# A change to a kernel

A Trainium2 kernel in raw Bass. Each change is traced through the code before it is run; then its result is given, and at the end why.

## The inputs

From the reference program:

~~~python
D_MODEL = 1024
BATCH = 1
SEQ = 512
DEPTH = 2
N_CONV_LAYERS = DEPTH // 2
N_ATTN_LAYERS = DEPTH - N_CONV_LAYERS
CONV_WIDTH = 3
HEAD_DIM = 64
N_HEADS = D_MODEL // HEAD_DIM
BRANCHES = ((128, 1), (512, 4), (2048, 16))
N_BRANCHES = len(BRANCHES)
Q_WIDTH = N_BRANCHES * N_HEADS * HEAD_DIM
D_FF = -(-8 * D_MODEL // (3 * 256)) * 256
ROPE_THETA = 10000.0
RMS_EPS = 1e-6
NEG_INF = -1e30
DEPTH_2 = 1
D_MIX = D_MODEL
N_Q_HEADS = 8
N_KV_HEADS = 2
Q_PER_KV = N_Q_HEADS // N_KV_HEADS
D_ATTN = N_Q_HEADS * HEAD_DIM
D_CONV = D_MIX - D_ATTN
CONV_WIDTH_2 = 31
WINDOW = 128
BLOCK = 128
N_BUCKETS = 32
MAX_EXACT = N_BUCKETS // 2
MAX_DISTANCE = 128
D_FF_2 = int(math.ceil(8 * D_MODEL / 3 / 256) * 256)
EPS = 1e-6
D_Q = N_Q_HEADS * HEAD_DIM
D_KV = N_KV_HEADS * HEAD_DIM
D_IN = D_Q + 2 * D_KV + 2 * D_CONV
_drawn_inputs = setup_inputs
def setup_inputs(seed=0):
    out = dict(first_inputs(seed))
    for name, value in second_inputs(seed + 1).items():
        if name != "x":
            out[name + "_2"] = value
    return out
def setup_inputs(seed=0):
    import zlib
    import numpy as np
    out = dict(_drawn_inputs(seed))
    spreads = {}
    factors = {'ffn_post_g_2': 3.055, 'conv_dw_b_2': 3.68, 'conv_ln_b_2': 7.568, 'attn_sinks_2': 8.0}
    for name, (base, spread) in spreads.items():
        noise = np.random.default_rng([zlib.crc32(name.encode()), seed]).standard_normal(out[name].shape)
        drawn = base * np.exp(spread * noise) if base else spread * noise
        out[name] = __import__('jax').numpy.asarray(drawn.astype(out[name].dtype))
    for name, factor in factors.items():
        out[name] = (out[name] * factor).astype(out[name].dtype)
    return out
~~~

## The kernel

This version passes the check below. Parts that the changes do not touch are left out, as marked.

~~~python
import itertools
import math
from contextlib import ExitStack
import numpy as np
import concourse.bass as bass
from concourse import mybir
F32 = mybir.dt.float32
F32R = mybir.dt.float32r
BF16 = mybir.dt.bfloat16
I32 = mybir.dt.int32
ACT = mybir.ActivationFunctionType
ALU = mybir.AluOpType
AX = mybir.AxisListType
P = 128
S = 512
D = 1024
KC = D // P
D_FF = 2816
FC = D_FF // P
# ... lines 20 to 24 left out
TAPS2 = 31
C2 = 512
CB = C2 // P
PE_BLOCK = CB - 1
PE_TAPS = [16, 15]
# ... lines 30 to 36 stand in the diff
CONV_OUT = CONV_IN + 12
FFN_A = CONV_OUT + 4
DOWN_A = FFN_A + FC
QKV = DOWN_A + FC // 2
ATT_OUT = QKV + 4 * GROUP
FFN_B = ATT_OUT + 4
# ... lines 43 to 48 left out
FFN_C = OUT2B + 2
DOWN_C = FFN_C + FC
UNITS = DOWN_C + FC // 2
EV_GROUP = 8
EV_CONV, EV_FFN_A = 0, 12
EV_QKV = EV_FFN_A + FC
EV_FFN_B = EV_QKV + 4 * EV_GROUP
EV_IN2 = EV_FFN_B + FC
EV_FFN_C = EV_IN2 + 7
G_MIX_PRE, G_MIX_POST, G_FFN_PRE, G_FFN_POST = 0, 16, 32, 48
# ... lines 59 to 67 left out
SINK = LNB + CB
# ... lines 69 to 74 stand in the diff
    def __init__(self, eng, sem):
        self.eng, self.sem, self.n, self.i, self.per = eng, sem, 0, None, 0
    def mark(self, ins):
        ins.then_inc(self.sem, 1)
        self.n += 1
# ... lines 80 to 82 left out
    def wait(self, back=0):
        self.eng.wait_ge(self.sem, self.value(back))
    def link(self, ins):
        self.mark(ins)
        self.wait()
    def enter(self, i, per):
        self.i, self.per, self.start = i, per, self.n
# ... lines 90 to 93 left out
def run(i, per, v):
    return v if i is None else per * i + v
# ... lines 96 to 114 left out
FILL_B = 22
# ... lines 116 to 121 left out
def program(nc, x_t, pos, w_all, par, par2, masks, ident_c, zr_c, rel, onehot, skew, out_t):
    ctx = ExitStack()
    with ctx:
        cursor = [-(-nc.sbuf_base // 32) * 32]
        def sb(name, shape, dt=F32, at=None):
            size = int(np.prod(shape[1:])) * (2 if dt == BF16 else 4)
            if at is None:
                at = cursor[0]
                cursor[0] += -(-size // 32) * 32
            assert at + size <= nc.sbuf_usable_end, (name, at + size)
            return nc.alloc_sbuf_tensor_at(name, shape, dt, offset=at)
        def sem(name):
            return ctx.enter_context(nc.semaphore(name))
        h = sb("h", [P, KC, S])
        w_raw = [sb(f"w_raw{p}", [P, UNIT]) for p in range(2)]
        w_hi = [sb(f"w_hi{p}", [P, UNIT], F32R) for p in range(2)]
        w_lo = [sb(f"w_lo{p}", [P, UNIT], F32R) for p in range(2)]
        x_hi_at = cursor[0]
        x_hi = sb("x_hi", [P, KC, S], F32R)
        x_lo = sb("x_lo", [P, KC, S], F32R)
        part = sb("part", [P, KC, S], at=x_hi_at)
        region = cursor[0]
# ... lines 144 to 149 stand in the diff
        mix_lo = sb("mix_lo", [P, KC, S], F32R, at=region + 2 * K16)
        tail = region + 3 * K16
# ... lines 152 to 165 left out
        u2 = sb("u2", [P, CB, S + 32], at=u2_at)
# ... lines 167 to 171 left out
        work = sb("work", [P, 6, S])
        r_pre = sb("r_pre", [P, S])
# ... lines 174 to 176 left out
        mask_b = sb("mask_b", [P, 3 * P], BF16)
        ident = sb("ident", [P, P])
        ident_b = sb("ident_b", [P, P], BF16)
        zr = sb("zr", [P, P + 3])
        ones = sb("ones", [P, P])
        eps_t = sb("eps_t", [P, 1])
        r_col = sb("r_col", [P, 8])
        st = sb("st", [P, 96])
        ACC, TMP, RQ = 0, 3, 5
# ... lines 186 to 208 left out
        bank = [ctx.enter_context(nc.psum_tensor(f"bank{i}", [P, S], F32)) for i in range(8)]
        w_landed = [sem(f"w_landed{p}") for p in range(2)]
        w_rounded = sem("w_rounded")
        w_split = sem("w_split")
        unit_done = sem("unit_done")
        evac = sem("evac")
# ... lines 215 to 222 left out
        out_written = sem("out_written")
# ... lines 224 to 230 stand in the diff
        yr_ready = sem("yr_ready")
        h_ready = sem("h_ready")
        xhi_done = sem("xhi_done")
        x_ready = sem("x_ready")
        xsq_done = sem("xsq_done")
        xacc_done = sem("xacc_done")
        xstat_done = sem("xstat_done")
        xr_ready = sem("xr_ready")
        mixf_ready = sem("mixf_ready")
        mixhi_done = sem("mixhi_done")
        mix_ready = sem("mix_ready")
# ... lines 242 to 247 left out
        rcol_ps = sem("rcol_ps")
        rcol_ready = sem("rcol_ready")
# ... lines 250 to 287 left out
        part_saved = sem("part_saved")
# ... lines 289 to 305 left out
        PRE_GAIN = [G_MIX_PRE, G_FFN_PRE, None, G_FFN_PRE + KC, G2_MIX_PRE, G2_FFN_PRE]
# ... lines 307 to 315 left out
        def gain(col):
            return par_s[:, col:col + 1]
# ... lines 318 to 326 left out
        def _(sp):
# ... lines 328 to 337 left out
            sp.dma_start(onehot_s[0:33, :], onehot).then_inc(tables_loaded, 16)
            sp.dma_start(pos_i[:], pos.to_broadcast([P, S])).then_inc(tables_loaded, 16)
            with sp.Fori(1, UNITS // 2) as i:
                for p in range(2):
                    sp.wait_ge(w_split, 2 * i + (p - 1))
# ... lines 343 to 352 stand in the diff
            pool.memset(eps_t[:], EPS).then_inc(consts_ready, 1)
            pool.wait_ge(b_rowcopied, 1)
            for n in range(8):
                pool.wait_ge(unit_done, CONV_IN + 4 + n)
# ... lines 357 to 364 left out
        def _(act):
            order = SelfOrder(act, act_order)
# ... lines 367 to 379 stand in the diff
            def round_piece(u, n):
                if n == 0:
                    act.wait_ge(w_landed[u % 2], 16 * (u // 2))
                    act.wait_ge(unit_done, u - 1)
                round_parts(u, parts_of(u)[2 * n:2 * n + 2], n == 3)
# ... lines 385 to 418 stand in the diff
                    for m in range(2):
                        nc.scalar.activation(work[:, 2 + m, :], work[:, m, :], ACT.Silu).then_inc(silu_done, 1)
                    if not first:
                        round_unit(u0 + l + 2, i, 4)
                    for m in range(2):
                        act.wait_ge(fff_ready, run(i, 4, sil + l + m + 1))
                        c = l + m if i is None else 4 * i + (l + m)
                        nc.scalar.activation(ff_hi[:, c, :], work[:, 4 + m, :], ACT.Copy).then_inc(ffhi_done, 1)
                    round_unit(u0 + l + 3, i, 4)
                nc.scalar.preload_act_table(ACT.Silu)
                pair(0, first=True)
                with act.Fori(0, (FC - 2) // 4) as i:
# ... lines 431 to 436 stand in the diff
                for l in (8, 9):
                    if u0 + l + 2 < UNITS:
                        round_unit(u0 + l + 2)
            act.wait_ge(par_loaded, 16)
            act.wait_ge(consts_ready, 2)
            for n in range(PIECES):
                act.wait_ge(first_landed[n], 16 * 3)
                for p in range(2):
                    ins = nc.scalar.activation(w_hi[p][:, piece(n)], w_raw[p][:, piece(n)], ACT.Copy)
                    if n == PIECES - 1:
                        ins.then_inc(w_rounded, 1)
# ... lines 448 to 460 stand in the diff
                        act.wait_ge(mixf_ready, b + 1)
                        nc.scalar.activation(mix_hi[:, b, :], cg[:, m, :], ACT.Copy).then_inc(mixhi_done, 1)
                if l:
# ... lines 464 to 475 stand in the diff
                if name[0] == "S":
# ... lines 477 to 486 left out
                elif name == "V3":
                    for a in range(2):
# ... lines 489 to 493 left out
                        nc.scalar.activation(ln_l[o_rows, a, :], ln_l[o_rows, a, :], ACT.Exp,
                                             scale=-1.0).then_inc(at_rl, 1)
            def move_qk(group):
                act.wait_ge(rope_done, 6 * group + 6)
                for half in range(2):
                    for j in range(4):
# ... lines 500 to 506 stand in the diff
# ... lines 507 to 524 left out
            for n, (pair, names) in enumerate(GROUP_STEPS):
# ... lines 526 to 535 left out
                if fill and fill[0] == 0 and fill[2]:
# ... lines 537 to 539 left out
                    else:
                        act.wait_ge(unit_done, ATT_OUT + 2)
                    nc.scalar.activation(part[:, m, :], bank[2 + m % 2][:], ACT.Copy).then_inc(fill_saved, 1)
                    if m == KC - 1:
# ... lines 544 to 558 stand in the diff
                    for m in range(2):
                        act.wait_ge(evac, EV_IN2 + l + 1)
# ... lines 561 to 623 left out
            for b in range(CB):
                act.wait_ge(ln_scaled, b + 1)
                nc.scalar.activation(c2[:, b, :], c2[:, b, :], ACT.Silu, bias=par2_s[:, LNB + b:LNB + b + 1],
# ... lines 627 to 632 stand in the diff
            round_unit(OUT2B)
            for m in range(4):
                if m < 3:
                    act.wait_ge(pw_done, m + 1)
                else:
                    act.wait_ge(unit_done, PW2 + 1)
# ... lines 639 to 655 stand in the diff
                if n == 0:
# ... lines 657 to 733 stand in the diff
                n = 2 * ((l + 2) % 4)
                return bank[n], bank[n + 1]
            def ffn(u0, ev, t, sil):
                def pair(l, i=None, first=False):
                    dve.wait_ge(unit_done, run(i, 4, u0 + l + 1))
                    b = banks_of(l)
                    scaled(work[:, 0, :], b[0][:])
                    scaled(work[:, 1, :], b[1][:]).then_inc(evac, 1)
                    if not first:
                        rest_unit(u0 + l + 2, i, 4)
                    dve.wait_ge(unit_done, run(i, 4, u0 + l + 2))
                    b = banks_of(l + 1)
                    order.mark(scaled(work[:, 4, :], b[0][:]))
                    scaled(work[:, 5, :], b[1][:]).then_inc(evac, 1)
                    dve.wait_ge(silu_done, run(i, 4, sil + l + 2))
                    order.wait()
                    v.tensor_tensor(work[:, 4, :], work[:, 4, :], work[:, 2, :], ALU.mult).then_inc(fff_ready, 1)
                    dve.wait_ge(evac, run(i, 4, ev + l + 2))
                    v.tensor_tensor(work[:, 5, :], work[:, 5, :], work[:, 3, :], ALU.mult).then_inc(fff_ready, 1)
                    rest_unit(u0 + l + 3, i, 4)
                    for m in range(2):
                        dve.wait_ge(ffhi_done, run(i, 4, sil + l + m + 1))
                        c = l + m if i is None else 4 * i + (l + m)
                        v.tensor_tensor(ff_lo[:, c, :], work[:, 4 + m, :], ff_hi[:, c, :].bitcast(F32),
                                        ALU.subtract).then_inc(ff_ready, 1)
                dve.wait_ge(xr_ready, t + 1)
                pair(0, first=True)
                with dve.Fori(0, (FC - 2) // 4) as i:
                    order.enter(i, 2)
                    pair(2, i)
                    pair(4, i)
                order.leave((FC - 2) // 4)
            def down(u0):
                with dve.Fori(0, 4) as i:
# ... lines 768 to 773 stand in the diff
# ... lines 774 to 808 left out
            for l in range(12):
# ... lines 810 to 843 left out
                else:
# ... lines 845 to 854 left out
                    for m in range(2):
                        v.tensor_tensor(cg[:, m, :], cg[:, m, :], cv[:, m, :], ALU.mult).then_inc(mixf_ready, 1)
                    for m in range(2):
                        c = 2 * g3 + m
                        dve.wait_ge(mixhi_done, c + 1)
                        v.tensor_tensor(mix_lo[:, c, :], cg[:, m, :], mix_hi[:, c, :].bitcast(F32),
# ... lines 861 to 867 stand in the diff
            transition(1)
            ffn(FFN_A, EV_FFN_A, 1, 0)
            down(DOWN_A)
            transition(2)
# ... lines 872 to 884 stand in the diff
                    dve.wait_ge(rope_done, 6 * group + lam)
                v.scalar_tensor_tensor(turned[:, 0, :], b[0][:], f, cos_t[:], ALU.mult, ALU.mult)
# ... lines 887 to 984 left out
            for lam in range(GROUP):
                if lam < 7:
                    dve.wait_ge(unit_done, QKV + lam + 1)
                if lam < 6:
# ... lines 989 to 994 stand in the diff
                if lam == 7:
                    rest_unit(QKV + GROUP)
# ... lines 997 to 1024 left out
            for n, (pair, names) in enumerate(GROUP_STEPS):
# ... lines 1026 to 1037 left out
                elif fill and fill[0] == 1:
# ... lines 1039 to 1041 left out
                    else:
                        dve.wait_ge(unit_done, ATT_OUT + 3)
                    dve.wait_ge(fill_saved, m + 1)
# ... lines 1045 to 1050 stand in the diff
            transition(3)
# ... lines 1052 to 1058 stand in the diff
            dve.wait_ge(xr_ready, 5)
            early = [(tap, b) for tap in range(TAPS2) for b in range(2)]
# ... lines 1061 to 1064 left out
            def conv_taps(n):
                for tap, b in [taps.pop(0) for _ in range(min(n, len(taps)))]:
# ... lines 1067 to 1070 left out
                    else:
                        order.wait(1)
                        ins = v.scalar_tensor_tensor(c2[:, b, :], src, w, c2[:, b, :], ALU.mult, ALU.add)
# ... lines 1074 to 1079 stand in the diff
                        order.wait()
                    order.mark(scaled(work[:, 0, :], b[0][:]))
                    scaled(work[:, 1, :], b[1][:]).then_inc(evac, 1)
# ... lines 1083 to 1169 left out
            for m in range(4):
                dve.wait_ge(mixhi_done, 2 * KC + 4 + m + 1)
# ... lines 1172 to 1177 stand in the diff
            transition(6)
        @block.tensor
        def _(pe):
            mm = nc.tensor.matmul
            def products(out, w, hi, lo, start, stop, flip=False, **kw):
                pairs = ((w[0], hi), (w[0], lo), (w[1], hi))
                for n, (a, b) in enumerate(pairs):
                    ins = mm(out, b if flip else a, a if flip else b,
# ... lines 1186 to 1216 stand in the diff
                            pe.wait_ge(first_split, k // 2 + 1)
# ... lines 1218 to 1247 stand in the diff
            def rows(u, c, hi, lo, start=False, i=None):
                pe.wait_ge(w_split, run(i, 2, u + 1))
                for kk in range(2):
                    n = 2 * c + kk if i is None else 2 * 2 * i + (2 * c + kk)
                    for m in range(KC):
# ... lines 1253 to 1273 stand in the diff
                    pe.wait_ge(ff_ready, base + 2 * c + 2)
# ... lines 1275 to 1281 left out
            def projection(t, u0, ev, ready):
                pe.wait_ge(evac, ev)
                for c in range(4):
                    pe.wait_ge(mix_ready, ready[c])
                    if c < 3:
                        rows(u0 + c, c, mix_hi, mix_lo, start=c == 0)
# ... lines 1288 to 1294 stand in the diff
            pe.wait_ge(b_rowcopied, 1)
            for l in range(2, 12):
                unit(CONV_IN + l, l, EV_CONV)
            projection(1, CONV_OUT, EV_FFN_A, [2, 4, 6, 8])
# ... lines 1299 to 1308 stand in the diff
                    cols = slice(t * P, (t + 1) * P)
# ... lines 1310 to 1322 left out
            def attend(group, pair, name):
# ... lines 1324 to 1389 left out
                elif name == "FACTORPERM":
                    pe.wait_ge(at_cm, cnt(1, 1))
                    for r in range(4):
                        ins = mm(bank[5][:, 0:8], zr[:, 3 - r:3 - r + P], cm[:, 8 * r:8 * r + 8],
# ... lines 1394 to 1402 stand in the diff
# ... lines 1403 to 1583 left out
            for m in range(KC):
                if m == 4:
                    pe.wait_ge(mix_ready, 2 * KC + 8)
                for kk in range(2):
                    ins = products(bank[OUT2_BANK[m]][:], weights(OUT2B, kk * D + m * P), mix_hi[:, 4 + kk, :],
                                   mix_lo[:, 4 + kk, :], m >= 4 and kk == 0, False)
            ins.then_inc(unit_done, 1)
            pe.wait_ge(mix_ready, 2 * KC + 8)
            last_rows(5, OUT2B + 1, 3, mix_hi, mix_lo, OUT2_BANK)
            ffn(5, FFN_C, EV_FFN_C)
            down(6, DOWN_C, EV_FFN_C + FC, 2 * FC)
def columns_unit(w, cols):
    k = w.shape[0] // P
    return w[:, cols].reshape(k, P, len(cols)).transpose(1, 0, 2).reshape(P, -1)
# ... lines 1598 to 1608 left out
    def ffn(gate, up, down):
        for g in range(FC // 2):
            units.append(columns_unit(gate, 256 * g + r256))
            units.append(columns_unit(up, 256 * g + r256))
        units.extend(rows_units(down))
# ... lines 1614 to 1695 left out
    out_t = nc.dram_tensor("out_t", (KC, P, S), F32, kind="ExternalOutput").ap()
# ... lines 1697 to 1699 left out
~~~

## The check

Each version is built for the chip and then run in the instruction-level simulator with its race detector on. The run must end, and the outputs must be finite and agree with the reference within bounds. A version can fail by a data race, a semaphore race, a deadlock, NaN or inf, wrong values, a read of memory that it has not written, or a refusal by the build. The simulator fills memory that was never written with NaN and refuses most reads of bytes that still belong to an earlier tile.

## Change 1, to the kernel above

~~~diff
--- before.py
+++ after.py
@@ -30,7 +30,6 @@
 OUT2_BANK = [4, 5, 6, 7, 0, 1, 2, 3]
 UNIT = 2048
 GROUP = 9
-WARM = 30
 MOVE = 8 * 16
 PIECES = 4
 CONV_IN = 0
@@ -69,6 +68,28 @@
 P2COLS = SINK + 8
 POST_GAIN = [None, G_MIX_POST, G_FFN_POST, G_MIX_POST + KC, G_FFN_POST + KC, G2_MIX_POST, G2_FFN_POST]
 LAST_ROWS = [None, FFN_A - 1, QKV - 1, FFN_B - 1, IN2 - 1, FFN_C - 1, UNITS - 1]
+HALF_S = S // 2
+Y_ORDER = [None] + [list(range(KC)) if t == 5 else [4, 5, 6, 7, 0, 1, 2, 3] for t in range(1, 7)]
+Y_PARTS = (3, 5)
+def tokens(hf):
+    return slice(hf * HALF_S, (hf + 1) * HALF_S)
+def slot(u):
+    stages = sum(u >= last + 2 for last in LAST_ROWS[1:])
+    return 2 if u - 1 in LAST_ROWS[1:] else (u + stages) % 2
+def y_count(t, hf, i):
+    return 15 * (t - 1) + KC * hf + i + 1
+def ysq_count(t, hf, i):
+    return 16 * (t - 1) + KC * hf + i + 1
+def yacc_count(t, hf, i):
+    return 12 * (t - 1) + 6 * hf + i
+def copied_count(t, i):
+    return KC * (t - 1) + i + 1
+def h_count(t, hf, m):
+    return 16 * (t - 1) + KC * hf + m + 1
+def x_count(t, hf, m):
+    return m + 1 if t == 0 else KC + 16 * (t - 1) + KC * hf + m + 1
+def xacc_count(t, hf, m):
+    return m if t == 0 else 7 + 14 * (t - 1) + 7 * hf + m
 PI_CLAMP = 3.1415925
 TWO_PI_1, TWO_PI_2, TWO_PI_3 = 6.28125, 1.9350051879882812e-3, 3.0199159819567528e-7
 class SelfOrder:
@@ -144,6 +165,8 @@
         ff_hi = sb("ff_hi", [P, FC, S], F32R)
         ff_lo = sb("ff_lo", [P, FC, S], F32R)
         cursor[0] += 2048
+        w_hi.append(sb("w_hi2", [P, UNIT], F32R, at=region + 54272))
+        w_lo.append(sb("w_lo2", [P, UNIT], F32R, at=region + 54272 + UNIT * 4))
         K16 = KC * S * 4
         y = sb("y", [P, KC, S], at=region)
         mix_hi = sb("mix_hi", [P, KC, S], F32R, at=region + K16)
@@ -224,7 +247,7 @@
         consts_ready = sem("consts_ready")
         casts_ready = sem("casts_ready")
         y_done = sem("y_done")
-        y_copied = sem("y_copied")
+        y_copied = [sem(f"y_copied{hf}") for hf in range(2)]
         ysq_done = sem("ysq_done")
         yacc_done = sem("yacc_done")
         ystat_done = sem("ystat_done")
@@ -343,10 +366,11 @@
                     sp.dma_start(w_raw[p][:], w_all[2 * i + p]).then_inc(w_landed[p], 16)
             sp.wait_ge(w_split, UNITS - 2)
             sp.dma_start(w_raw[0][:], w_all[UNITS - 1]).then_inc(w_landed[0], 16)
-            for m in range(KC):
-                sp.wait_ge(h_ready, KC * 5 + m + 1)
-                sp.dma_start(out_t[m], h[:, m, :]).then_inc(out_written, 16)
-            sp.wait_ge(out_written, 16 * KC)
+            for hf in range(2):
+                for m in range(KC):
+                    sp.wait_ge(h_ready, h_count(6, hf, m))
+                    sp.dma_start(out_t[m][:, tokens(hf)], h[:, m, tokens(hf)]).then_inc(out_written, 16)
+            sp.wait_ge(out_written, 16 * 2 * KC)
         @block.gpsimd
         def _(pool):
             pool.memset(ones[:], 1.0).then_inc(consts_ready, 1)
@@ -367,13 +391,19 @@
             def round_unit(u, i=None, per=0):
                 p = u % 2
                 act.wait_ge(w_landed[p], run(i, 8 * per, 16 * (u // 2)))
-                if u >= 2:
+                if u in LAST_ROWS[1:]:
+                    act.wait_ge(unit_done, u - 1)
+                elif u - 1 in LAST_ROWS[1:]:
+                    if u == FFN_A:
+                        act.wait_ge(mix_ready, KC)
+                elif u - 2 in LAST_ROWS[1:] or u - 3 in LAST_ROWS[1:]:
+                    act.wait_ge(unit_done, u - 2)
+                elif u >= 2:
                     act.wait_ge(unit_done, run(i, per, u - 1))
                 round_parts(u, parts_of(u), True)
             def round_parts(u, parts, last):
-                p = u % 2
                 for part, g in parts:
-                    ins = nc.scalar.activation(w_hi[p][:, part], w_raw[p][:, part], ACT.Copy,
+                    ins = nc.scalar.activation(w_hi[slot(u)][:, part], w_raw[u % 2][:, part], ACT.Copy,
                                                scale=1.0 if g is None else g)
                 if last:
                     ins.then_inc(w_rounded, 1)
@@ -385,34 +415,64 @@
             def rstd(stat, out, width, ready):
                 order.link(nc.scalar.activation(out, stat, ACT.Ln, bias=eps_t[:], scale=1.0 / width))
                 nc.scalar.activation(out, out, ACT.Exp, scale=-0.5).then_inc(ready, 1)
-            def post_norm(t):
-                for m in range(KC):
-                    act.wait_ge(y_copied, KC * (t - 1) + m + 1)
-                    if m >= 3:
-                        act.wait_ge(yacc_done, 6 * (t - 1) + m - 2)
-                    dst = work[:, ACC if m == 0 else 1 + m % 2, :]
-                    nc.scalar.activation(dst, y[:, m, :], ACT.Square).then_inc(ysq_done, 1)
-                if LAST_ROWS[t] + 2 < UNITS:
-                    round_unit(LAST_ROWS[t] + 2)
-                nc.scalar.preload_act_table_set("natural_log_exp_and_others")
-                act.wait_ge(ystat_done, t)
-                rstd(bank[0][:], work[:, RQ, :], D, yr_ready)
-            def pre_norm_block(t, m):
+            def y_square(t, hf, i):
+                c, m = tokens(hf), Y_ORDER[t][i]
+                if hf == 0 or t in Y_PARTS:
+                    act.wait_ge(y_copied[hf], copied_count(t, i))
+                    seen = y[:, m, c]
+                else:
+                    if i < KC - 1:
+                        act.wait_ge(y_done, y_count(t, hf, i))
+                    else:
+                        act.wait_ge(unit_done, LAST_ROWS[t] + 1)
+                    seen = bank[m][:, c]
+                if i >= 3:
+                    act.wait_ge(yacc_done, yacc_count(t, hf, i - 2))
+                dst = work[:, ACC if i == 0 else 1 + i % 2, c]
+                nc.scalar.activation(dst, seen, ACT.Square).then_inc(ysq_done, 1)
+                if hf and t not in Y_PARTS:
+                    nc.scalar.activation(y[:, m, c], seen, ACT.Copy).then_inc(y_copied[1], 1)
+            def y_rstd(t, hf):
+                act.wait_ge(ystat_done, 2 * (t - 1) + hf + 1)
+                rstd(bank[0 if hf else 4][:, tokens(hf)], work[:, RQ, tokens(hf)], D, yr_ready)
+            def x_hi_block(t, m, hf=0, c=slice(0, S)):
                 scale = 1.0 if PRE_GAIN[t] is None else gain(PRE_GAIN[t] + m)
-                nc.scalar.activation(x_hi[:, m, :], h[:, m, :], ACT.Copy, scale=scale).then_inc(xhi_done, 1)
+                nc.scalar.activation(x_hi[:, m, c], h[:, m, c], ACT.Copy, scale=scale).then_inc(xhi_done, 1)
+            def x_square(t, m, hf=0, c=slice(0, S)):
                 if m >= 3:
-                    act.wait_ge(xacc_done, 7 * t + m - 2)
-                dst = work[:, ACC if m == 0 else 1 + m % 2, :]
-                nc.scalar.activation(dst, h[:, m, :], ACT.Square).then_inc(xsq_done, 1)
-            def pre_norm_rstd(t):
-                round_unit(LAST_ROWS[t] + 3 if t else 2)
+                    act.wait_ge(xacc_done, xacc_count(t, hf, m - 2))
+                dst = work[:, ACC if m == 0 else 1 + m % 2, c]
+                nc.scalar.activation(dst, h[:, m, c], ACT.Square).then_inc(xsq_done, 1)
+            def x_half(t, hf, m):
+                act.wait_ge(h_ready, h_count(t, hf, m))
+                x_hi_block(t, m, hf, tokens(hf))
+                x_square(t, m, hf, tokens(hf))
+            def x_rstd(t):
                 act.wait_ge(xstat_done, t + 1)
                 rstd(bank[3][:], r_pre[:], D, xr_ready)
-            def pre_norm(t):
+            def transition(t):
+                last = LAST_ROWS[t]
+                if t < 6:
+                    round_unit(last + 2)
                 for m in range(KC):
-                    act.wait_ge(h_ready, KC * (t - 1) + m + 1)
-                    pre_norm_block(t, m)
-                pre_norm_rstd(t)
+                    y_square(t, 0, m)
+                for m in range(3):
+                    y_square(t, 1, m)
+                y_rstd(t, 0)
+                for m in range(3, KC):
+                    y_square(t, 1, m)
+                    if t < 6:
+                        x_half(t, 0, m - 3)
+                if t < 6:
+                    x_half(t, 0, 5)
+                y_rstd(t, 1)
+                if t < 6:
+                    for m in (6, 7):
+                        x_half(t, 0, m)
+                    round_unit(last + 3)
+                    for m in range(KC):
+                        x_half(t, 1, m)
+                    x_rstd(t)
             def ffn(u0, ev, n, sil):
                 def pair(l, i=None, first=False):
                     act.wait_ge(evac, run(i, 4, ev + l + 1))
@@ -431,6 +491,7 @@
                     pair(2, i)
                     pair(4, i)
             def down(u0):
+                nc.scalar.preload_act_table_set("natural_log_exp_and_others")
                 with act.Fori(0, 4) as i:
                     for l in range(2):
                         round_unit(u0 + l + 2, i, 2)
@@ -448,13 +509,16 @@
                     elif p:
                         ins.then_inc(first_rounded, 1)
                 for m in (2 * n, 2 * n + 1):
-                    pre_norm_block(0, m)
-            pre_norm_rstd(0)
+                    x_hi_block(0, m)
+                    x_square(0, m)
+            round_unit(2)
+            x_rstd(0)
             for l in range(12):
                 if l == 5:
                     for n, dst in enumerate((sin_t, cos_t)):
                         act.wait_ge(angle_ready, n + 1)
                         nc.scalar.activation(dst[:], (work[:, 4, :], work[:, 5, :])[n], ACT.Sin).then_inc(trig_done, 1)
+                    nc.scalar.preload_act_table_set("natural_log_exp_and_others")
                 if l % 3 == 2:
                     for m in range(2):
                         b = 2 * (l // 3) + m
@@ -464,12 +528,10 @@
                     round_unit(l + 2)
             for l in range(3):
                 round_unit(CONV_OUT + l + 2)
-            post_norm(1)
-            pre_norm(1)
+            transition(1)
             ffn(FFN_A, EV_FFN_A, 0, 0)
             down(DOWN_A)
-            post_norm(2)
-            pre_norm(2)
+            transition(2)
             def attend(group, pair, name):
                 def cnt(per, n):
                     return pair_count(group, pair, per, n)
@@ -500,7 +562,6 @@
                         at = 64 * (j % 2) + 32 * half
                         act.dma_start(qk[at:at + 32, j // 2::2, :],
                                       qk_next[32 * j:32 * j + 32, half::2, :]).then_inc(qk_moved, 16)
-            nc.scalar.preload_act_table_set("natural_log_exp_and_others")
             for lam in range(1, GROUP - 2):
                 round_unit(QKV + lam + 2)
             move_qk(0)
@@ -544,15 +605,14 @@
                         round_unit(ATT_OUT + 2)
                 elif n == FILL_B + 1:
                     round_unit(ATT_OUT + 3)
+                elif n == FILL_B + 5:
+                    round_unit(FFN_B)
             for b in (6, 7):
                 mix_hi_block(b)
-            round_unit(FFN_B)
-            post_norm(3)
-            pre_norm(3)
+            transition(3)
             ffn(FFN_B, EV_FFN_B, 1, FC)
             down(DOWN_B)
-            post_norm(4)
-            pre_norm(4)
+            transition(4)
             act.wait_ge(par2_loaded, 16)
             for l in range(7):
                 if l in (1, 3):
@@ -627,6 +687,7 @@
                                      scale=par2_s[:, LNG + b:LNG + b + 1]).then_inc(z_done, 1)
                 act.wait_ge(z_done, b + 1)
                 nc.scalar.activation(x_hi[:, b, :], c2[:, b, :], ACT.Copy).then_inc(zhi_done, 1)
+            nc.scalar.preload_act_table_set("natural_log_exp_and_others")
             round_unit(PW2)
             for n in range(2, 4):
                 save_part(n)
@@ -639,17 +700,15 @@
                 nc.scalar.activation(mix_hi[:, 4 + m, :], bank[m][:], ACT.Copy).then_inc(mixhi_done, 1)
             round_unit(OUT2B + 1)
             round_unit(FFN_C)
-            post_norm(5)
-            pre_norm(5)
+            transition(5)
             ffn(FFN_C, EV_FFN_C, 2, 2 * FC)
             down(DOWN_C)
-            post_norm(6)
+            transition(6)
         @block.vector
         def _(dve):
             order = SelfOrder(dve, dve_order)
             v = nc.vector
             def rest_unit(u, i=None, per=0):
-                p = u % 2
                 dve.wait_ge(w_rounded, run(i, per, u + 1))
                 rest_parts(u, parts_of(u), True)
             def rest_piece(u, n):
@@ -657,77 +716,93 @@
                     dve.wait_ge(w_rounded, u + 1)
                 rest_parts(u, parts_of(u)[n:n + 1], n == 7)
             def rest_parts(u, parts, last):
-                p = u % 2
+                raw, lo = w_raw[u % 2], w_lo[slot(u)]
                 for part, g in parts:
-                    hi = w_hi[p][:, part].bitcast(F32)
+                    hi = w_hi[slot(u)][:, part].bitcast(F32)
                     if g is None:
-                        ins = v.tensor_tensor(w_lo[p][:, part], w_raw[p][:, part], hi, ALU.subtract)
+                        ins = v.tensor_tensor(lo[:, part], raw[:, part], hi, ALU.subtract)
                     else:
-                        ins = v.scalar_tensor_tensor(w_lo[p][:, part], w_raw[p][:, part], g, hi,
-                                                     ALU.mult, ALU.subtract)
+                        ins = v.scalar_tensor_tensor(lo[:, part], raw[:, part], g, hi, ALU.mult, ALU.subtract)
                 if last:
                     ins.then_inc(w_split, 1)
-            def xlo(t, m):
-                dve.wait_ge(xhi_done, KC * t + m + 1)
-                hi = x_hi[:, m, :].bitcast(F32)
+            def xlo(t, m, hf=0, c=slice(0, S)):
+                dve.wait_ge(xhi_done, x_count(t, hf, m))
+                hi = x_hi[:, m, c].bitcast(F32)
                 if PRE_GAIN[t] is None:
-                    ins = v.tensor_tensor(x_lo[:, m, :], h[:, m, :], hi, ALU.subtract)
+                    ins = v.tensor_tensor(x_lo[:, m, c], h[:, m, c], hi, ALU.subtract)
                 else:
-                    ins = v.scalar_tensor_tensor(x_lo[:, m, :], h[:, m, :], gain(PRE_GAIN[t] + m), hi,
+                    ins = v.scalar_tensor_tensor(x_lo[:, m, c], h[:, m, c], gain(PRE_GAIN[t] + m), hi,
                                                  ALU.mult, ALU.subtract)
                 ins.then_inc(x_ready, 1)
-            def xadd(t, m):
+            def xadd(t, m, hf=0, c=slice(0, S)):
                 if m < 1:
                     return
-                dve.wait_ge(xsq_done, KC * t + m + 1)
+                dve.wait_ge(xsq_done, x_count(t, hf, m))
                 if m > 1:
-                    dve.wait_ge(xacc_done, 7 * t + m - 1)
-                v.tensor_tensor(work[:, ACC, :], work[:, ACC, :], work[:, 1 + m % 2, :], ALU.add).then_inc(xacc_done, 1)
-            def post_norm(t):
-                last = LAST_ROWS[t]
+                    dve.wait_ge(xacc_done, xacc_count(t, hf, m - 1))
+                v.tensor_tensor(work[:, ACC, c], work[:, ACC, c], work[:, 1 + m % 2, c], ALU.add).then_inc(xacc_done, 1)
+            def y_copy(t, hf, i):
+                c, m = tokens(hf), Y_ORDER[t][i]
+                if hf and t not in Y_PARTS:
+                    return
+                if (hf, i) < (1, KC - 1):
+                    dve.wait_ge(y_done, y_count(t, hf, i))
+                else:
+                    dve.wait_ge(unit_done, LAST_ROWS[t] + 1)
+                if t == 3:
+                    ins = v.tensor_tensor(y[:, m, c], part[:, m, c], bank[m][:, c], ALU.add)
+                elif t == 5 and m >= 4:
+                    dve.wait_ge(part_saved, m - 3)
+                    ins = v.tensor_tensor(y[:, m, c], y[:, m, c], bank[OUT2_BANK[m]][:, c], ALU.add)
+                else:
+                    ins = v.tensor_copy(y[:, m, c], bank[OUT2_BANK[m] if t == 5 else m][:, c])
+                ins.then_inc(y_copied[hf], 1)
+            def y_add(t, hf, i):
+                if not 1 <= i <= 6:
+                    return
+                c = tokens(hf)
+                dve.wait_ge(ysq_done, ysq_count(t, hf, i))
+                if i > 1:
+                    dve.wait_ge(yacc_done, yacc_count(t, hf, i - 1))
+                v.tensor_tensor(work[:, ACC, c], work[:, ACC, c], work[:, 1 + i % 2, c], ALU.add).then_inc(yacc_done, 1)
+            def residual(t, hf, m):
+                c = tokens(hf)
+                if m == 0:
+                    dve.wait_ge(yr_ready, 2 * (t - 1) + hf + 1)
+                order.link(v.scalar_tensor_tensor(work[:, TMP + m % 2, c], y[:, m, c], gain(POST_GAIN[t] + m),
+                                                  work[:, RQ, c], ALU.mult, ALU.mult))
+                v.tensor_tensor(h[:, m, c], h[:, m, c], work[:, TMP + m % 2, c], ALU.add).then_inc(h_ready, 1)
+            def transition(t):
+                if t < 6:
+                    rest_unit(LAST_ROWS[t] + 2)
                 for m in range(KC):
-                    if m < KC - 1:
-                        dve.wait_ge(y_done, 7 * (t - 1) + m + 1)
-                    else:
-                        dve.wait_ge(unit_done, last + 1)
-                    if t == 3:
-                        v.tensor_tensor(y[:, m, :], part[:, m, :], bank[m][:], ALU.add).then_inc(y_copied, 1)
-                    elif t != 5:
-                        v.tensor_copy(y[:, m, :], bank[m][:]).then_inc(y_copied, 1)
-                    elif m < 4:
-                        v.tensor_copy(y[:, m, :], bank[OUT2_BANK[m]][:]).then_inc(y_copied, 1)
-                    else:
-                        dve.wait_ge(part_saved, m - 3)
-                        v.tensor_tensor(y[:, m, :], y[:, m, :], bank[OUT2_BANK[m]][:], ALU.add).then_inc(y_copied, 1)
-                    if m >= 2:
-                        dve.wait_ge(ysq_done, KC * (t - 1) + m)
-                        if m > 2:
-                            dve.wait_ge(yacc_done, 6 * (t - 1) + m - 2)
-                        v.tensor_tensor(work[:, ACC, :], work[:, ACC, :], work[:, 1 + (m - 1) % 2, :],
-                                        ALU.add).then_inc(yacc_done, 1)
-                if last + 2 < UNITS:
-                    rest_unit(last + 1)
-                    rest_unit(last + 2)
-                dve.wait_ge(yr_ready, t)
-            def residual(t, m):
-                order.mark(v.scalar_tensor_tensor(work[:, TMP + m % 2, :], y[:, m, :], gain(POST_GAIN[t] + m),
-                                                  work[:, RQ, :], ALU.mult, ALU.mult))
-                if t < 6 and m == 1:
-                    xlo(t, 0)
-                order.wait()
-                v.tensor_tensor(h[:, m, :], h[:, m, :], work[:, TMP + m % 2, :], ALU.add).then_inc(h_ready, 1)
-            def transition(t):
-                post_norm(t)
+                    y_copy(t, 0, m)
+                    y_add(t, 0, m - 1)
+                for m in range(3):
+                    y_copy(t, 1, m)
+                    y_add(t, 1, m - 1)
                 for m in range(KC):
-                    residual(t, m)
-                    if t < 6 and m >= 2:
-                        xlo(t, m - 1)
-                        xadd(t, m - 2)
+                    residual(t, 0, m)
+                    if m + 3 < KC:
+                        y_copy(t, 1, m + 3)
+                        y_add(t, 1, m + 2)
+                    if t < 6 and m >= 1:
+                        xlo(t, m - 1, 0, tokens(0))
+                        xadd(t, m - 2, 0, tokens(0))
                 if t < 6:
-                    xlo(t, KC - 1)
-                    xadd(t, KC - 2)
-                    xadd(t, KC - 1)
+                    xlo(t, KC - 1, 0, tokens(0))
+                    xadd(t, KC - 2, 0, tokens(0))
+                    xadd(t, KC - 1, 0, tokens(0))
                     rest_unit(LAST_ROWS[t] + 3)
+                for m in range(KC):
+                    residual(t, 1, m)
+                    if t < 6 and m >= 1:
+                        xlo(t, m - 1, 1, tokens(1))
+                        xadd(t, m - 2, 1, tokens(1))
+                if t < 6:
+                    xlo(t, KC - 1, 1, tokens(1))
+                    xadd(t, KC - 2, 1, tokens(1))
+                    xadd(t, KC - 1, 1, tokens(1))
             def scaled(dst, src, r=None):
                 return v.tensor_tensor(dst, src, r_pre[:] if r is None else r, ALU.mult)
             def banks_of(l):
@@ -768,6 +843,8 @@
                     for l in range(2):
                         rest_unit(u0 + l + 2, i, 2)
                 rest_unit(u0 + 10)
+                if u0 + 11 < UNITS:
+                    rest_unit(u0 + 11)
             dve.wait_ge(par_loaded, 16)
             for n in range(PIECES):
                 for p in range(2):
@@ -861,7 +938,7 @@
                                         ALU.subtract).then_inc(mix_ready, 1)
                 if l:
                     rest_unit(l + 2)
-            for l in range(2):
+            for l in range(3):
                 rest_unit(CONV_OUT + l + 2)
             dve.wait_ge(trig_done, 2)
             dve.wait_ge(skew_written, 16 * 8)
@@ -872,13 +949,10 @@
             dve.wait_ge(xr_ready, 3)
             v.tensor_tensor(cos_t[:], cos_t[:], r_pre[:], ALU.mult)
             order.mark(v.tensor_tensor(sin_t[:], sin_t[:], r_pre[:], ALU.mult))
-            dve.wait_ge(rcol_ps, 1)
-            v.tensor_copy(r_col[:], bank[2][:, 0:8]).then_inc(rcol_ready, 1)
             v.memset(cm, 0.0).then_inc(at_out, 1)
             for b in range(3):
                 order.mark(v.memset(v1s[b][:, :, :, HD:2 * HD], 1.0))
             order.wait()
-            dve.wait_ge(rcol_ready, 1)
             def rotate_first(lam, b, group):
                 f = 1.0 if lam % 2 else HD ** -0.5
                 if group or lam:
@@ -989,6 +1063,9 @@
                     rotate_first(lam, banks_of(lam), 0)
                     rotate_second(lam, banks_of(lam), 0)
                 elif lam == 6:
+                    dve.wait_ge(rcol_ps, 1)
+                    v.tensor_copy(r_col[:], bank[0][:, 0:8]).then_inc(rcol_ready, 1)
+                    dve.wait_ge(rcol_ready, 1)
                     take_v0()
                 if 1 <= lam <= GROUP - 3:
                     rest_unit(QKV + lam + 2)
@@ -1045,6 +1122,8 @@
                     v.tensor_tensor(part[:, m, :], part[:, m, :], bank[2 + m % 2][:], ALU.add).then_inc(fill_added, 1)
                     if m == 1:
                         rest_unit(ATT_OUT + 3)
+                    elif m == 5:
+                        rest_unit(FFN_B)
             for b in (6, 7):
                 mix_lo_block(b)
             dve.wait_ge(fill_added, KC)
@@ -1052,7 +1131,6 @@
             ffn(FFN_B, EV_FFN_B, 3, FC)
             down(DOWN_B)
             transition(4)
-            order.mark(v.memset(u2[:, :, 0:TAPS2 - 1], 0.0))
             dve.wait_ge(par2_loaded, 16)
             order.mark(v.tensor_scalar(nsink, par2_s[:, SINK:SINK + 8], -1.0, None, ALU.mult))
             order.wait()
@@ -1074,6 +1152,8 @@
                     order.mark(ins)
             for l in range(7):
                 dve.wait_ge(unit_done, IN2 + l + 1)
+                if l == 1:
+                    order.mark(v.memset(u2[:, :, 0:TAPS2 - 1], 0.0))
                 b = banks_of(l)
                 if l in (0, 2):
                     if l:
@@ -1172,6 +1252,7 @@
                 v.tensor_tensor(mix_lo[:, 4 + m, :], bank[m][:], mix_hi[:, 4 + m, :].bitcast(F32),
                                 ALU.subtract).then_inc(mix_ready, 1)
             rest_unit(OUT2B + 1)
+            rest_unit(FFN_C)
             transition(5)
             ffn(FFN_C, EV_FFN_C, 5, 2 * FC)
             down(DOWN_C)
@@ -1186,31 +1267,50 @@
                              start=start and n == 0, stop=stop and n == 2, **kw)
                 return ins
             def weights(u, at, n=P):
-                return w_hi[u % 2][:, at:at + n], w_lo[u % 2][:, at:at + n]
-            def block_of(u, m, b, ks, hi=None, lo=None):
-                hi, lo = (x_hi, x_lo) if hi is None else (hi, lo)
+                return w_hi[slot(u)][:, at:at + n], w_lo[slot(u)][:, at:at + n]
+            def block_of(u, m, b, ks, c=slice(0, S)):
                 for k in ks:
-                    ins = products(b[m][:], weights(u, k * 256 + m * P), hi[:, k, :], lo[:, k, :], k == 0, k == KC - 1)
+                    ins = products(b[m][:, c], weights(u, k * 256 + m * P), x_hi[:, k, c], x_lo[:, k, c],
+                                   k == 0, k == KC - 1, skip_group_check=c != slice(0, S))
                 return ins
             def banks_of(l):
                 n = 2 * ((l + 2) % 4)
                 return bank[n], bank[n + 1]
-            def unit(u, l, ev, i=None, per=0, hi=None, lo=None):
-                pe.wait_ge(w_split, run(i, per, u + 1))
-                if l >= 4:
-                    pe.wait_ge(evac, run(i, per, ev + l - 3))
+            def unit(u, l, ev):
+                pe.wait_ge(w_split, u + 1)
+                if l >= 3:
+                    pe.wait_ge(evac, ev + max(l - 3, 1))
                 for m in range(2):
-                    ins = block_of(u, m, banks_of(l), range(KC), hi, lo)
+                    ins = block_of(u, m, banks_of(l), range(KC))
                 ins.then_inc(unit_done, 1)
             def xstat(t):
-                pe.wait_ge(xacc_done, 7 * (t + 1))
+                pe.wait_ge(xacc_done, 7 + 14 * t)
                 mm(bank[3][:], ones[:], work[:, 0, :], start=True, stop=True).then_inc(xstat_done, 1)
+            def y_stat(t, hf):
+                c = tokens(hf)
+                b = bank[0 if hf else 4]
+                pe.wait_ge(y_copied[1], copied_count(t, KC - 1 if hf else 0))
+                pe.wait_ge(yacc_done, yacc_count(t, hf, 6))
+                mm(b[:, c], ones[:], work[:, 0, c], start=True, stop=False)
+                pe.wait_ge(ysq_done, ysq_count(t, hf, KC - 1))
+                mm(b[:, c], ones[:], work[:, 2, c], start=False, stop=True).then_inc(ystat_done, 1)
             def first_units(t, u):
+                pe.wait_ge(w_split, u + 2)
+                for hf in range(2):
+                    for k in range(KC):
+                        pe.wait_ge(x_ready, x_count(t, hf, k))
+                        if hf == 0 and k == 0:
+                            pe.wait_ge(y_copied[1], copied_count(t, 3))
+                        for l in range(2):
+                            for m in range(2):
+                                ins = block_of(u + l, m, banks_of(l), [k], tokens(hf))
+                            if hf and k == KC - 1:
+                                ins.then_inc(unit_done, 1)
+                        if hf == 0 and k == 3:
+                            y_stat(t, 1)
+                xstat(t)
+            def very_first_units(u):
                 early = 5
-                if t:
-                    for _ in range(WARM):
-                        mm(bank[1][:, 0:3 * P], ident_b[:], mask_b[:], start=True, stop=True)
-                    pe.wait_ge(w_split, u + 2)
                 def first_piece(k):
                     if k % 2 == 0:
                         if k // 2 < PIECES - 1:
@@ -1218,30 +1318,28 @@
                         else:
                             pe.wait_ge(w_split, 2)
                 for k in range(early):
-                    if t == 0:
-                        first_piece(k)
-                    pe.wait_ge(x_ready, KC * t + k + 1)
+                    first_piece(k)
+                    pe.wait_ge(x_ready, k + 1)
                     for l in range(2):
                         for m in range(2):
                             block_of(u + l, m, banks_of(l), [k])
                 for l in range(2):
                     for k in range(early, KC):
                         if l == 0:
-                            if t == 0:
-                                first_piece(k)
-                            pe.wait_ge(x_ready, KC * t + k + 1)
+                            first_piece(k)
+                            pe.wait_ge(x_ready, k + 1)
                         for m in range(2):
                             ins = block_of(u + l, m, banks_of(l), [k])
                     ins.then_inc(unit_done, 1)
                     if l == 0:
-                        xstat(t)
-                pe.wait_ge(xr_ready, t + 1)
+                        xstat(0)
+                pe.wait_ge(xr_ready, 1)
             def ffn(t, u0, ev):
                 first_units(t, u0)
                 with pe.Fori(0, (FC - 2) // 4) as i:
                     for l in range(2, 6):
                         pe.wait_ge(w_split, run(i, 4, u0 + l + 1))
-                        pe.wait_ge(evac, run(i, 4, ev + max(l - 3, 0)))
+                        pe.wait_ge(evac, run(i, 4, ev + (0, 1, 1, 2)[l - 2]))
                         for m in range(2):
                             ins = block_of(u0 + l, m, banks_of(l), range(KC))
                         ins.then_inc(unit_done, 1)
@@ -1253,21 +1351,25 @@
                         ins = products(bank[m][:], weights(u, kk * D + m * P), hi[:, n, :], lo[:, n, :],
                                        start and kk == 0, False)
                 ins.then_inc(unit_done, 1)
-            def last_rows(t, u, c, hi, lo, banks=range(KC), fresh=False):
+            def last_rows(t, u, c, hi, lo, banks=list(range(KC)), fresh=False):
                 pe.wait_ge(w_split, u + 1)
-                for m in range(KC):
-                    for kk in range(2):
-                        n = 2 * c + kk
-                        ins = products(bank[banks[m]][:], weights(u, kk * D + m * P), hi[:, n, :], lo[:, n, :],
-                                       fresh and kk == 0, kk == 1)
-                    if m < KC - 1:
-                        ins.then_inc(y_done, 1)
-                    else:
-                        ins.then_inc(unit_done, 1)
-                pe.wait_ge(yacc_done, 6 * t)
-                mm(bank[0][:], ones[:], work[:, 0, :], start=True, stop=False)
-                pe.wait_ge(ysq_done, KC * t)
-                mm(bank[0][:], ones[:], work[:, 2, :], start=False, stop=True).then_inc(ystat_done, 1)
+                for hf in range(2):
+                    s = tokens(hf)
+                    for i, m in enumerate(Y_ORDER[t]):
+                        if hf:
+                            pe.wait_ge(y_copied[0], copied_count(t, i))
+                        for kk in range(2):
+                            n = 2 * c + kk
+                            ins = products(bank[banks[m]][:, s], weights(u, kk * D + m * P), hi[:, n, s], lo[:, n, s],
+                                           fresh and kk == 0, kk == 1, skip_group_check=hf == 1)
+                        if (hf, i) < (1, KC - 1):
+                            ins.then_inc(y_done, 1)
+                        else:
+                            ins.then_inc(unit_done, 1)
+                        if (hf, i) == (1, 1):
+                            y_stat(t, 0)
+                if t == 6:
+                    y_stat(t, 1)
             def down(t, u0, ev, base):
                 pe.wait_ge(evac, ev)
                 for c in range(2):
@@ -1288,7 +1390,7 @@
                     else:
                         last_rows(t, u0 + c, c, mix_hi, mix_lo)
             pe.wait_ge(consts_ready, 2)
-            first_units(0, CONV_IN)
+            very_first_units(CONV_IN)
             pe.wait_ge(tables_loaded, 16 * 6)
             mm(bank[2][0:8, 0:384], rel_s[0:33, :], onehot_s[0:33, :], start=True, stop=True).then_inc(b_row, 1)
             pe.wait_ge(casts_ready, 2)
@@ -1299,10 +1401,6 @@
             ffn(1, FFN_A, EV_FFN_A)
             down(2, DOWN_A, EV_QKV, 0)
             first_units(2, QKV)
-            for n in range(8):
-                cols = slice(n, S, 4) if n < 4 else slice((n - 4) * P, (n - 3) * P)
-                ins = mm(bank[2][:, n:n + 1], r_pre[0:1, cols], ones[0:1, 0:1], start=True, stop=True)
-            ins.then_inc(rcol_ps, 1)
             def v0_unit(u):
                 pe.wait_ge(w_split, u + 1)
                 for t in range(4):
@@ -1394,9 +1492,13 @@
                                  start=r == 0, stop=r == 3)
                     ins.then_inc(at_perm, 1)
             for lam in range(2, 6):
-                if lam == 3:
-                    pe.wait_ge(rcol_ready, 1)
                 unit(QKV + lam, lam, EV_QKV)
+            pe.wait_ge(xr_ready, 3)
+            pe.wait_ge(evac, EV_QKV + 3)
+            for n in range(8):
+                cols = slice(n, S, 4) if n < 4 else slice((n - 4) * P, (n - 3) * P)
+                ins = mm(bank[0][:, n:n + 1], r_pre[0:1, cols], ones[0:1, 0:1], start=True, stop=True)
+            ins.then_inc(rcol_ps, 1)
             pe.wait_ge(evac, EV_QKV + 4)
             v0_unit(QKV + 6)
             pe.wait_ge(evac, EV_QKV + 6)
~~~

### Trace

1. Diff in order.
- `WARM` goes. `HALF_S`, `Y_ORDER`, `slot` and count helpers arrive.
- A third pair `w_hi2`/`w_lo2` at `region + 54272`, 16384 bytes.
- `y_copied` becomes two semaphores; output DMAs are per half.
- ACT: new waits in `round_unit`, `transition` by halves, `round_unit(last+1)` earlier, table preloads moved.
- DVE: `y_copy`, `y_add`, `residual` by halves, extra `rest_unit` calls, the `r_col` copy moves to bank 0 at `lam == 6`, the `u2` pad memset moves to `l == 1`.
- PE: `y_stat` (banks 4 and 0), `first_units`, `last_rows` by halves, new `evac` waits, rcol matmuls moved.

2. Do the slots rotate safely? CONV_OUT=12, FFN_A=16, DOWN_A=38, QKV=49, ATT_OUT=85, FFN_B=89. Slots: 14→0, 15→1, 16→2, 17→(17+1)%2=0, 18→1, 19→0.
- Unit 17 needs unit 14 done: `unit_done >= u-2` = 15, so unit 14 is done.
- Unit 18 needs 15: `>= 16`, good. Unit 19 needs 17: the default `u-1` = 18, good.
- At t=2: 47→0, 48→1, 49→2, 50→0, 51→1, same pattern.
- Loops advance by 4 or 2, so `slot` parity holds within each loop. `w_raw` stays `u % 2`, matching `sp`.

3. Does slot 2 destroy `ff_lo`? `ff_hi` takes 45056 bytes, so slot 2 covers `ff_lo` chunks 4.5 to 12.5. Unit 49 is rounded after `round_unit(48)`, which waited `unit_done >= 47`, so unit 46 (chunks 16,17) is done and chunk 12 (unit 44) has been read. In the other direction, `ff_lo` chunk 4 is written in `pair(4)`, after unit u0+4 finished; u0 is past. Closed. Space is inside the `region` allocation (90112+2048 bytes), so nothing grows.

4. Slot 2 elsewhere.
- FFN_A waits `mix_ready >= KC`, after the last `cg` read by DVE.
- QKV: ACT's DMAs in `move_qk` write `qk` after `rope_done >= 6`, which DVE reaches past `unit_done >= QKV + 1`, so unit QKV is read.
- IN2: the pad memset now follows `unit_done >= IN2+2`, so unit IN2 is read.
- FFN_C is rounded after `unit_done >= PW2+1`, past the convolution buffers' printed readers.
- FFN_B is rounded at `FILL_B + 5`, inside attention. The layout of attention buffers and the step list are left out; this stays unverified.

5. Counts of the y side. `last_rows` gives 8 + 7 = 15 `y_done`, then `unit_done`; `y_count` uses 15. Squares 16 per t; adds i=1..6 twice, 12 per t. `y_copied[0]` gets 8 from DVE; `y_copied[1]` gets 8 from ACT, or from DVE for t=3,5. Could two engines' increments mix? PE `y_stat(t,1)` waits for all 8, ACT waits for that stat, DVE waits `yr_ready`, so the next t's producer is ordered behind.

6. The x side: t=0 gives 8, later t 16; `x_count` matches. Adds 7 then 14 per t; `xstat` waits 7+14t. At t=1 that is 21. `h_count` 16 per t; the output waits `16*2*KC` for 16 DMAs. Good.

7. Work buffers. `y_square` i=3 rewrites `work[2]` after `yacc` 1, whose add read it; i=7 waits add 5, the last reader of `work[2]`. `x_square(t,0,0)` overwrites `work[0]` first half after `y_rstd(t,0)`, which follows the stat matmuls. The second half uses disjoint columns and starts after `y_rstd(t,1)`. Closed.

8. PSUM in `last_rows`. Second-half writes to a bank wait `y_copied[0] >= copied_count(t,i)`, so DVE's read of that bank is over. Bank 4 stat waits `y_copied[1] >= copied_count(t,0)`; for t=5 `OUT2_BANK[0]` is 4 as well. A start clears written-bits over the bank (Trainium skill, PSUM page), but both halves of bank 4 are finished. With `fresh`, the second half's clear hits a completed first half. Bank 0 stat waits all eight copies.

9. `first_units`. k=0 starts banks 4–7: second-half copies up to i=3 are waited, and `x_ready` for k=0 follows ACT's read of the bank 4 stat. The half loop is outside k, so the second half's start clears no open sum. `skip_group_check` covers the halves. Bank 0 is reused by l=2: ACT read the second stat before any `x_half(t,1,...)`, and the second-half `x_ready` was waited. Bank 3 is reused by l=3 after `ev + 1`; DVE's first ffn evacuation follows `xr_ready`, and the printed QKV and IN2 code waits `xr_ready` 3 and 5 beforehand.

10. Loop waits in `ffn`. Unit 4i+l needs evacuation count 4i+l-3; given 4i+(0,1,1,2) for l=2..5 against needed -1,0,1,2. Enough, and unit 4i+3 waits only for unit 4i's evacuation, which DVE reaches before making unit 4i+3's split. No cycle.

11. Does the transition deadlock?
- DVE m=1 needs square (1,3), issued by ACT before `x_half(0,0)`.
- m=4 needs square (1,6), then `xlo(3)`; `x_half(3)` needs add 1, done at m=3.
- m=6 needs `x_half(5)`, needing add 3, done at m=5.
- m=7 `xlo(6)` needs ACT past `y_rstd(t,1)`, which needs PE after k=3: `x_ready` 0..3 are given by DVE m=4, and `yacc` 6 also at m=4. It moves.
- ACT's and DVE's unit sequences agree: 14,15,16; then u0+10, u0+11; then last+2, last+3; DVE's `m == 5` matches ACT's FFN_B round. The load of unit u waits `w_split >= u-1`, met each time.

12. Overlays. `part` and `x_hi` share bytes at t=3: `x_hi[:, m, c0]` is written after `h_ready`, hence after `part` c0 was read; c1 is other columns. At t=5 `y` is updated in place by column half after `part_saved`.

13. rcol. PE waits `xr_ready >= 3` and `evac >= EV_QKV+3`, so unit 2's banks 0,1 are empty. DVE copies bank 0 at `lam == 6`, before `take_v0` needs `r_col`. Does `v0_unit` write bank 0 before that copy? No `rcol_ready` wait is printed on PE, and the bank choice in `v0_unit` is left out. Its wait of `EV_QKV + 4` is the count that frees banks 2,3 (unit 3), which fits but does not prove them. Open.

14. `u2` pad: the marked memset precedes conv taps; an `order.wait()` follows in the l=1 branch. Removing the WARM matmuls removes only bank 1 scratch writes. Preloads change tables only; the functions get correct sets.

15. No printed line shows a fault. Riskiest are slot 2 at FFN_B inside attention, and bank 0 for `r_col`, both resting on lines left out; the riskiest visible access, the bank 4 stat, is closed by `y_copied[1]`. The forecast is a pass, with a data race as the main alternative.

Verdict before the run: it passes the check (chance of passing: 70 in 100).

### Result

The version passed the check. It also gave the right result on a Trainium2 chip.

## Why change 1 passed

A near version failed with a data race:

~~~text
PsumBankConflict: PSUM bank conflict (core 0): DVE READ(bank0) and the earlier Activation READ(bank0) both use PSUM bank 0, partitions 0-31, and nothing orders them: the earlier instruction is Activation instruction #53 and engine DVE is only synchronized with Activation instructions through #52.
Prior Instruction I-337 : ACT Activation wait:S[y_done]>=1 out=[dt.float32@work_85_set:[[3072, 128], [1, 256]]] in=[dt.float32@bank0_set:[[512, 128], [1, 256]], 0, 1, 0] func=ActivationFunctionType.Square  update:S[ysq_done]++1
[cut]
~~~

From that version to this one (the hunks that bear on the fault; 6 others are left out):

~~~diff
--- before.py
+++ after.py
@@ -70,6 +70,6 @@
 LAST_ROWS = [None, FFN_A - 1, QKV - 1, FFN_B - 1, IN2 - 1, FFN_C - 1, UNITS - 1]
 HALF_S = S // 2
-COPIED = [None] + [tuple(range(KC)) if t in (3, 5) else (0, 4, 5, 6, 7) for t in range(1, 7)]
-COPIED_BEFORE = [None] + [sum(len(c) for c in COPIED[1:t]) for t in range(1, 8)]
+Y_ORDER = [None] + [list(range(KC)) if t == 5 else [4, 5, 6, 7, 0, 1, 2, 3] for t in range(1, 7)]
+Y_PARTS = (3, 5)
 def tokens(hf):
     return slice(hf * HALF_S, (hf + 1) * HALF_S)
@@ -416,24 +416,24 @@
                 order.link(nc.scalar.activation(out, stat, ACT.Ln, bias=eps_t[:], scale=1.0 / width))
                 nc.scalar.activation(out, out, ACT.Exp, scale=-0.5).then_inc(ready, 1)
-            def y_square(t, hf, m):
-                c = tokens(hf)
-                if COPIED[t] == tuple(range(KC)):
-                    act.wait_ge(y_copied[hf], copied_count(t, m))
+            def y_square(t, hf, i):
+                c, m = tokens(hf), Y_ORDER[t][i]
+                if hf == 0 or t in Y_PARTS:
+                    act.wait_ge(y_copied[hf], copied_count(t, i))
                     seen = y[:, m, c]
                 else:
-                    if (hf, m) < (1, KC - 1):
-                        act.wait_ge(y_done, y_count(t, hf, m))
+                    if i < KC - 1:
+                        act.wait_ge(y_done, y_count(t, hf, i))
                     else:
                         act.wait_ge(unit_done, LAST_ROWS[t] + 1)
                     seen = bank[m][:, c]
-                    if hf and m in COPIED[t]:
-                        nc.scalar.activation(y[:, m, c], seen, ACT.Copy).then_inc(y_copied[1], 1)
-                if m >= 3:
-                    act.wait_ge(yacc_done, yacc_count(t, hf, m - 2))
-                dst = work[:, ACC if m == 0 else 1 + m % 2, c]
+                if i >= 3:
+                    act.wait_ge(yacc_done, yacc_count(t, hf, i - 2))
+                dst = work[:, ACC if i == 0 else 1 + i % 2, c]
                 nc.scalar.activation(dst, seen, ACT.Square).then_inc(ysq_done, 1)
+                if hf and t not in Y_PARTS:
+                    nc.scalar.activation(y[:, m, c], seen, ACT.Copy).then_inc(y_copied[1], 1)
             def y_rstd(t, hf):
                 act.wait_ge(ystat_done, 2 * (t - 1) + hf + 1)
-                rstd(bank[0][:, tokens(hf)], work[:, RQ, tokens(hf)], D, yr_ready)
+                rstd(bank[0 if hf else 4][:, tokens(hf)], work[:, RQ, tokens(hf)], D, yr_ready)
             def x_hi_block(t, m, hf=0, c=slice(0, S)):
                 scale = 1.0 if PRE_GAIN[t] is None else gain(PRE_GAIN[t] + m)
@@ -742,10 +742,10 @@
                     dve.wait_ge(xacc_done, xacc_count(t, hf, m - 1))
                 v.tensor_tensor(work[:, ACC, c], work[:, ACC, c], work[:, 1 + m % 2, c], ALU.add).then_inc(xacc_done, 1)
-            def y_copy(t, hf, m):
-                c = tokens(hf)
-                if m not in COPIED[t] or (hf and COPIED[t] != tuple(range(KC))):
+            def y_copy(t, hf, i):
+                c, m = tokens(hf), Y_ORDER[t][i]
+                if hf and t not in Y_PARTS:
                     return
-                if (hf, m) < (1, KC - 1):
-                    dve.wait_ge(y_done, y_count(t, hf, m))
+                if (hf, i) < (1, KC - 1):
+                    dve.wait_ge(y_done, y_count(t, hf, i))
                 else:
                     dve.wait_ge(unit_done, LAST_ROWS[t] + 1)
@@ -1337,6 +1335,6 @@
                         xstat(0)
                 pe.wait_ge(xr_ready, 1)
-            def ffn(t, u0, ev, banks=list(range(KC))):
-                first_units(t, u0, banks)
+            def ffn(t, u0, ev):
+                first_units(t, u0)
                 with pe.Fori(0, (FC - 2) // 4) as i:
                     for l in range(2, 6):
~~~

The weakest place is a bank read by both ACT and DVE. In the near version, `COPIED` for t=1 is `(0, 4, 5, 6, 7)`, not all eight, so `y_square(1, 0, 0)` took `seen = bank[m][:, c]` after `y_done >= 1`. `y_copy(1, 0, 0)` copied the same bank 0 after the same count. I-337 is that Square: 256 columns, `wait:S[y_done]>=1`. The DVE partner is cut from the message; it is likely that copy. Both only read, but the Trainium skill's PSUM page states that two engines on one bank and quadrant collide, reads against reads included.

Now `if hf == 0 or t in Y_PARTS` makes ACT wait for `y_copied[hf]` and read `y`; only DVE reads the bank. In the second half of other stages, `y_copy` returns at once and ACT alone does both Square and Copy. Between halves, PE waits `y_copied[0]` for position i before writing that bank's second half. ACT's second-half read waits for the resulting `y_done` or `unit_done`, so DVE's first-half read is over. `residual` now always reads `y`, never a bank. The statistics go to banks 4 and 0, after the `y_copied[1]` waits.

The trace in hindsight. The forecast was right. Step 8 decided most of it: it closed PE's second-half writes against DVE's reads through `copied_count(t,i)`, and steps 5 and 9 closed the counts and bank reuse. The gap is the pair that failed nearby: no step asked whether ACT and DVE read one bank together, although `seen = y[:, m, c]` and the early `return` in `y_copy` answer it. Steps 4 and 13 rested on left-out lines (attention buffers at `FILL_B + 5`, the banks of `v0_unit`); the run settles both for this version. Step 14 asserted "the functions get correct sets" without tracing every function.

To carry over. When a change splits PSUM evacuation between ACT and DVE by halves, list for each bank and half which engine reads it, and require an order between the two engines even when both only read.
